# Start-up rework: half-width loading of the first modulation weights, a split first-chunk norm, earlier first projections, retuned task delays

A Trainium2 kernel in Tile, reviewed for correctness before it was run.

## The reference

~~~python
import math
import jax, jax.numpy as jnp
from jax import lax
import numpy as np
D_MODEL = 1024
BATCH = 1
SEQ = 1024
DEPTH = 2
DEC_BATCH = 8
DEC_SEQ = 1
PAST_LEN = 8192
PAGE_SIZE = 128
H_RET = 4
RET_DK = 128
RET_DV = 128
RET_W = H_RET * RET_DV
RET_CHUNK = 128
GM_GROUPS = 4
GM_CH = 128
GM_W = GM_GROUPS * GM_CH
GMLP_CHUNK = 128
MIX_W = RET_W + GM_W
IN_W = 4 * RET_W + 2 * GM_W
D_FF = 2048
CONV_W = 3
ROPE_BASE = 10000.0
EPS = 1e-6
kernel_name = "hybrid_retention_gmlp_convffn_step"
def rmsnorm(x, g):
    xf = x.astype(jnp.float32)
    r = lax.rsqrt(jnp.mean(xf * xf, axis=-1, keepdims=True) + EPS)
    return (xf * r).astype(x.dtype) * g
def modulate(h, shift, scale):
    return h * (1.0 + scale[:, None, :]) + shift[:, None, :]
def rope(x, pos):
    half = x.shape[-1] // 2
    freqs = jnp.exp(-math.log(ROPE_BASE) * jnp.arange(half, dtype=jnp.float32) / half)
    ang = pos.astype(jnp.float32)[:, None] * freqs[None, :]
    cos = jnp.cos(ang)[None, :, None, :]
    sin = jnp.sin(ang)[None, :, None, :]
    xf = x.astype(jnp.float32)
    x1, x2 = xf[..., :half], xf[..., half:]
    return jnp.concatenate([x1 * cos - x2 * sin, x1 * sin + x2 * cos], axis=-1)
def retention(q, k, v, s0):
    B, L, H, _ = q.shape
    C = RET_CHUNK if L % RET_CHUNK == 0 else L
    n = L // C
    lg = jnp.log1p(-jnp.exp2(-5.0 - jnp.arange(H, dtype=jnp.float32)))
    i = jnp.arange(C, dtype=jnp.float32)
    diff = i[:, None] - i[None, :]
    dmask = jnp.where(diff[None] >= 0.0,
                      jnp.exp(jnp.maximum(diff, 0.0)[None] * lg[:, None, None]), 0.0)
    q_dec = jnp.exp((i[:, None] + 1.0) * lg[None, :])
    k_dec = jnp.exp((C - 1.0 - i)[:, None] * lg[None, :])
    chunk_dec = jnp.exp(C * lg)
    def to_chunks(t):
        return t.reshape(B, n, C, H, t.shape[-1]).swapaxes(0, 1)
    def step(S, inp):
        qc, kc, vc = inp
        att = jnp.einsum('bihd,bjhd->bhij', qc, kc) * dmask[None]
        o = (jnp.einsum('bhij,bjhe->bihe', att, vc)
             + jnp.einsum('bihd,bhde->bihe', qc, S) * q_dec[None, :, :, None])
        S = (chunk_dec[None, :, None, None] * S
             + jnp.einsum('bjhd,bjhe->bhde', kc * k_dec[None, :, :, None], vc))
        return S, o
    S, o = lax.scan(step, s0, (to_chunks(q), to_chunks(k), to_chunks(v)))
    return o.swapaxes(0, 1).reshape(B, L, H, -1), S
def chunk_gmlp(u, v, w_s, b_s, ln_g):
    B, L, _ = u.shape
    vg = v.reshape(B, L, GM_GROUPS, GM_CH).astype(jnp.float32)
    mu = jnp.mean(vg, axis=-1, keepdims=True)
    var = jnp.mean(jnp.square(vg - mu), axis=-1, keepdims=True)
    vn = (vg - mu) * lax.rsqrt(var + EPS) * ln_g.astype(jnp.float32).reshape(GM_GROUPS, GM_CH)
    C = GMLP_CHUNK if L % GMLP_CHUNK == 0 else L
    n = L // C
    mask = jnp.tril(jnp.ones((C, C), dtype=bool))
    W = jnp.where(mask[None], w_s[:, :C, :C].astype(jnp.float32), 0.0)
    s = (jnp.einsum('gij,bnjgc->bnigc', W, vn.reshape(B, n, C, GM_GROUPS, GM_CH))
         + b_s[:, :C].astype(jnp.float32).T[None, None, :, :, None])
    out = u.astype(jnp.float32) * s.reshape(B, L, GM_W)
    return out.astype(u.dtype), vn.reshape(B, L, GM_W).astype(u.dtype)
def causal_dwconv(a, buf, w, b):
    L = a.shape[1]
    full = jnp.concatenate([buf.astype(a.dtype), a], axis=1)
    out = b + sum(full[:, t:t + L, :] * w[t] for t in range(CONV_W))
    return out, full[:, -(CONV_W - 1):, :]
def layer(x, c, pos, s_ret, conv_buf, w_ada, b_ada, g_mix, w_in, ret_gn_gain, gmlp_ln_gain,
          w_s, b_s, w_out, g_ffn, w_up, conv_w, conv_b, w_down):
    B, L, _ = x.shape
    mod = jax.nn.silu(c) @ w_ada + b_ada
    sh1, sc1, gt1, sh2, sc2, gt2 = jnp.split(mod, 6, axis=-1)
    h = modulate(rmsnorm(x, g_mix), sh1, sc1)
    p = h @ w_in
    q, k, v, g, u, vv = jnp.split(p, [RET_W, 2 * RET_W, 3 * RET_W, 4 * RET_W, 4 * RET_W + GM_W], axis=-1)
    q = rope(q.reshape(B, L, H_RET, RET_DK), pos)
    k = rope(k.reshape(B, L, H_RET, RET_DK), pos) * (RET_DK ** -0.5)
    v = v.reshape(B, L, H_RET, RET_DV).astype(jnp.float32)
    o, s_new = retention(q, k, v, s_ret.astype(jnp.float32))
    mu = jnp.mean(o, axis=-1, keepdims=True)
    var = jnp.mean(jnp.square(o - mu), axis=-1, keepdims=True)
    o = (o - mu) * lax.rsqrt(var + EPS) * ret_gn_gain.astype(jnp.float32).reshape(H_RET, RET_DV)
    o_ret = (jax.nn.silu(g.astype(jnp.float32)) * o.reshape(B, L, RET_W)).astype(x.dtype)
    o_gm, v_rows = chunk_gmlp(jax.nn.gelu(u), jax.nn.gelu(vv), w_s, b_s, gmlp_ln_gain)
    mix = jnp.concatenate([o_ret, o_gm], axis=-1) @ w_out
    x = x + gt1[:, None, :] * mix
    h2 = modulate(rmsnorm(x, g_ffn), sh2, sc2)
    a, buf_new = causal_dwconv(h2 @ w_up, conv_buf, conv_w, conv_b)
    f = jax.nn.silu(a[..., :D_FF]) * a[..., D_FF:]
    x = x + gt2[:, None, :] * (f @ w_down)
    return x, s_new.astype(s_ret.dtype), buf_new, v_rows
def setup_inputs(seed: int = 0) -> dict:
    key = jax.random.key(seed)
    ks = jax.random.split(key, 24)
    def nrm(k, shape, s):
        return jax.random.normal(k, shape, jnp.float32) * s
    D = D_MODEL
    return {
        "x_prompt": nrm(ks[0], (BATCH, SEQ, D), 1.0),
        "x_sample": nrm(ks[1], (DEC_BATCH, DEC_SEQ, D), 1.0),
        "state_ret": nrm(ks[2], (DEPTH, DEC_BATCH, H_RET, RET_DK, RET_DV), 0.5),
        "state_conv": nrm(ks[3], (DEPTH, DEC_BATCH, CONV_W - 1, 2 * D_FF), 1.0),
        "c_prompt": nrm(ks[4], (BATCH, D), 1.0),
        "c_sample": nrm(ks[5], (DEC_BATCH, D), 1.0),
        "w_ada": nrm(ks[6], (DEPTH, D, 6 * D), D ** -0.5),
        "b_ada": nrm(ks[7], (DEPTH, 6 * D), 0.01),
        "g_mix": 1.0 + nrm(ks[8], (DEPTH, D), 0.01),
        "w_in": nrm(ks[9], (DEPTH, D, IN_W), D ** -0.5),
        "ret_gn_gain": 1.0 + nrm(ks[10], (DEPTH, RET_W), 0.01),
        "gmlp_ln_gain": 1.0 + nrm(ks[11], (DEPTH, GM_W), 0.01),
        "w_s": nrm(ks[12], (DEPTH, GM_GROUPS, GMLP_CHUNK, GMLP_CHUNK), GMLP_CHUNK ** -0.5),
        "b_s": 1.0 + nrm(ks[13], (DEPTH, GM_GROUPS, GMLP_CHUNK), 0.1),
        "w_out": nrm(ks[14], (DEPTH, MIX_W, D), MIX_W ** -0.5),
        "g_ffn": 1.0 + nrm(ks[15], (DEPTH, D), 0.01),
        "w_up": nrm(ks[16], (DEPTH, D, 2 * D_FF), D ** -0.5),
        "conv_w": nrm(ks[17], (DEPTH, CONV_W, 2 * D_FF), CONV_W ** -0.5),
        "conv_b": nrm(ks[18], (DEPTH, 2 * D_FF), 0.01),
        "w_down": nrm(ks[19], (DEPTH, D_FF, D), D_FF ** -0.5),
        "g_final": 1.0 + nrm(ks[20], (D,), 0.01),
    }
def reference(x_prompt, x_sample, state_ret, state_conv, c_prompt, c_sample, w_ada, b_ada, g_mix,
              w_in, ret_gn_gain, gmlp_ln_gain, w_s, b_s, w_out, g_ffn, w_up, conv_w, conv_b,
              w_down, g_final):
    pos_p = jnp.arange(SEQ, dtype=jnp.int32)
    pos_s = PAST_LEN + jnp.arange(DEC_SEQ, dtype=jnp.int32)
    nb = x_prompt.shape[0]
    xp, xs = x_prompt, x_sample
    ret_p, conv_p, ret_s, conv_s, v_s = [], [], [], [], []
    for l in range(DEPTH):
        params = (w_ada[l], b_ada[l], g_mix[l], w_in[l], ret_gn_gain[l], gmlp_ln_gain[l], w_s[l],
                  b_s[l], w_out[l], g_ffn[l], w_up[l], conv_w[l], conv_b[l], w_down[l])
        s0 = jnp.zeros((nb, H_RET, RET_DK, RET_DV), jnp.float32)
        b0 = jnp.zeros((nb, CONV_W - 1, 2 * D_FF), xp.dtype)
        xp, sp, bp, _ = layer(xp, c_prompt, pos_p, s0, b0, *params)
        xs, ss, bs, vs = layer(xs, c_sample, pos_s, state_ret[l], state_conv[l], *params)
        ret_p.append(sp); conv_p.append(bp); ret_s.append(ss); conv_s.append(bs); v_s.append(vs)
    y_prompt = rmsnorm(xp, g_final)
    y_sample = rmsnorm(xs, g_final)
    new_ret_prompt = jnp.stack(ret_p)
    new_conv_prompt = jnp.stack(conv_p)
    new_ret_sample = jnp.stack(ret_s)
    new_conv_sample = jnp.stack(conv_s)
    new_gmlp_v_sample = jnp.stack(v_s)
    return (y_prompt, y_sample, new_ret_prompt, new_conv_prompt, new_ret_sample, new_conv_sample, new_gmlp_v_sample)
_drawn_inputs = setup_inputs
def setup_inputs(seed=0):
    import zlib
    import numpy as np
    out = dict(_drawn_inputs(seed))
    spreads = {}
    factors = {'g_mix': 5.33,
     'ret_gn_gain': 8.0,
     'gmlp_ln_gain': 5.633,
     'g_ffn': 5.493,
     'conv_b': 7.856,
     'g_final': 5.91}
    for name, (base, spread) in spreads.items():
        noise = np.random.default_rng([zlib.crc32(name.encode()), seed]).standard_normal(out[name].shape)
        drawn = base * np.exp(spread * noise) if base else spread * noise
        out[name] = __import__('jax').numpy.asarray(drawn.astype(out[name].dtype))
    for name, factor in factors.items():
        out[name] = (out[name] * factor).astype(out[name].dtype)
    return out
~~~

## The kernel before

This version passed the check below.

Parts that the change does not touch are left out, as marked.

~~~python
from contextlib import ExitStack
import concourse.bass as bass
import concourse.tile as tile
from concourse import mybir
from concourse._compat import with_exitstack
F32 = mybir.dt.float32
F32R = mybir.dt.float32r
I32 = mybir.dt.int32
ACTF = mybir.ActivationFunctionType
ALU = mybir.AluOpType
AX = mybir.AxisListType
DEPTH = 2
D = 1024
SEQ = 1024
NB = 8
T = SEQ + NB
CW = 344
NC3 = 3
KT = 8
DFF = 2048
EPS = 1e-6
PAST = 8192
SLOT = T + 2
NSLOT = 23
QW = CW // 4
RS = 64.0 / 9.0
GAMMA = [1.0 - 2.0 ** (-5.0 - h) for h in range(4)]
P_GMIX, P_GFFN, P_GN, P_LN, P_CW, P_CB, P_ADA, P_W00, P_B0, NPAR = 0, 8, 16, 20, 24, 120, 152, 200, 204, 208
OUT_GROUPS = ((0, 1, 4), (5, 2), (3, 6, 7))
DOWN_GROUPS = ((0, 1), (2, 3), (4, 5), (6, 7), (8, 9, 10), (11, 12), (13, 14, 15))
DOWN_AFTER = {2: 0, 4: 1, 6: 2, 8: 3, 11: 4, 15: 5}
GROUPS3 = ((0, 1, 2), (3, 4, 5), (6, 7))
ORDER = (2, 0, 1)
RAW = 2
BUDGET = 2
ADA = (1, 0, 2, 3, 4, 5)
KB = 1.31
# ... lines 38 to 73 left out
):
    nc = tc.nc
    cp = ctx.enter_context(tc.tile_pool(name="const", bufs=1))
    lp = ctx.enter_context(tc.tile_pool(name="layer", bufs=1))
    tp = ctx.enter_context(tc.tile_pool(name="slots", bufs=NSLOT))
    sp = ctx.enter_context(tc.tile_pool(name="small", bufs=2))
    pb = ctx.enter_context(tc.tile_pool(name="pbank", bufs=8, space=bass.MemoryType.PSUM))
    dp = ctx.enter_context(tc.tile_pool(name="dram", bufs=2, space=bass.MemoryType.DRAM))
    side = Side()
    count = [0]
    def slot(name, dt=F32):
        count[0] += 1
        return tp.tile([128, SLOT], dt, tag="t", name=f"{name}_{count[0]}")
    def bank(name):
        count[0] += 1
        return pb.tile([128, 512], F32, tag="bank", name=f"{name}_{count[0]}")
    def big():
        return bank("big")
    def sps():
        return bank("side")
    def small(shape, name, bufs=2):
        count[0] += 1
        return sp.tile(shape, F32, tag=name, name=f"{name}_{count[0]}", bufs=bufs)
    def v3(t, off=0):
        return t[:, off:off + T].rearrange("p (c n) -> p c n", c=NC3)
    ident = cp.tile([128, 128], F32, name="ident")
    ones_m = cp.tile([128, 32], F32, name="ones_m")
    qms = [cp.tile([128, 8, 32], F32, name=f"qm{i}") for i in range(1)]
    tri = cp.tile([128, 128], F32, name="tri")
    dec = cp.tile([128, 16], F32, name="dec")
    pars = cp.tile([128, DEPTH, NPAR], F32, name="pars")
    gf = cp.tile([128, 8], F32, name="gf")
    X = cp.tile([128, KT, T], F32, name="X")
    XS = cp.tile([128, KT, NB], F32, name="XS")
    ACS = cp.tile([128, KT, NB], F32, name="ACS")
    Hh = cp.tile([128, KT, T + 2], F32R, name="Hh")
    Hl = cp.tile([128, KT, T + 2], F32R, name="Hl")
    Hhf = Hh.bitcast(F32)
    vrows = cp.tile([128, DEPTH, 4, NB], F32, name="vrows")
    craw = slot("craw")[:, 0:256].rearrange("p (k b) -> p k b", k=KT)
    scond = cp.tile([128, KT, 32], F32, name="scond")
    pieces, units = [], []
    for l in range(DEPTH):
# ... lines 117 to 121 left out
        def group(g):
            return [w_in[l, 20 + g], w_in[l, 16 + g]]
        def rows(w, groups):
            o = 0
            for g in groups:
# ... lines 127 to 152 left out
    class Weights:
        def __init__(self):
            self.raw, self.split = {}, {}
            self.issued = self.started = self.done = self.n = self.unit = 0
        def issue(self, upto):
            while self.issued < min(upto, len(pieces)):
                t = slot("raw")
# ... lines 160 to 203 left out
    W = Weights()
    def mm3(out, whi, wlo, rhi, rlo, start, stop):
        nc.tensor.matmul(out, whi, rhi, start=start, stop=False)
        nc.tensor.matmul(out, whi, rlo, start=False, stop=False)
# ... lines 208 to 213 left out
    def unit(evac, R):
        u = W.get()
        a, b = None, small([128, 1], "wb", 4)
        for c in range(NC3):
            n, s = chunk(c, 2)
            ps = big()
            for k in range(KT):
                hi, lo = W.tile(u, k)
                mm3(ps[:, 0:n], hi, lo, Hh[:, k, s], Hl[:, k, s], k == 0, k == KT - 1)
                i = c * KT + k + 1
                if i in (3, 8, 21):
                    W.ahead()
                if i % 3 == 0 and i < NC3 * KT:
                    side.tick(KB)
            if c == 0:
                a = slot("row")
            if c == NC3 - 1:
                nc.scalar.activation(out=b, in_=ps[:, CW:CW + 1], func=ACTF.Copy)
            nc.vector.tensor_tensor(out=a[:, cols(c)], in0=ps[:, 0:CW], in1=R[:, cols(c)], op=ALU.mult)
        evac((a, b))
        side.tick(KB)
    def joint(evacs, norms, order, ready, R):
        u = W.get()
        ab = [(slot("row"), small([128, 1], "wb", 4)) for _ in evacs]
        for o, c in enumerate(order):
            n, s = chunk(c, 2)
            for i, (a, b) in enumerate(ab):
                ready(c, i)
                ps = big()
                for k in range(KT):
                    hi, lo = W.tile(u, i * 8 + k)
                    mm3(ps[:, 0:n], hi, lo, Hh[:, k, s], Hl[:, k, s], k == 0, k == KT - 1)
                    side.tick(KB / 3)
                nc.scalar.activation(out=a[:, cols(c)], in_=ps[:, 0:CW], func=ACTF.Copy)
                if c == NC3 - 1:
                    nc.scalar.activation(out=b, in_=ps[:, CW:CW + 1], func=ACTF.Copy)
                if (o, i) in ((1, 1), (2, 0)):
                    W.ahead()
        side.drain(*norms)
        for e, (a, b) in zip(evacs, ab):
            nc.vector.tensor_tensor(out=a[:, 0:T], in0=a[:, 0:T], in1=R[:, 0:T], op=ALU.mult)
            e((a, b))
    def partial(acts, gt, first):
        u = W.get(lazy=1)
        K = len(acts)
        for m in range(KT):
            i = 0
            for c in range(NC3):
                ps = big()
                for k, (ah, al) in enumerate(acts):
                    hi, lo = W.tile(u, m * K + k)
                    mm3(ps[:, 0:CW], hi, lo, ah[:, cols(c)], al[:, cols(c)], k == 0, k == K - 1)
                    i += 1
                    if i % 3 == 0 and i < NC3 * K:
                        side.tick(KB)
                x = X[:, m, cols(c)]
                nc.vector.scalar_tensor_tensor(
                    out=x, in0=ps[:, 0:CW], scalar=gt[:, m, 0:1], in1=x, op0=ALU.mult, op1=ALU.add)
            if first:
                nc.vector.tensor_copy(ACS[:, m], ps[:, CW - NB:CW])
            else:
                nc.vector.tensor_tensor(out=ACS[:, m], in0=ps[:, CW - NB:CW], in1=ACS[:, m], op=ALU.add)
            if m < 2 and W.done < u[-1] + 1:
                W.prepare()
            elif m >= 3:
                W.ahead()
            side.tick(KB)
    def rsqrt(x, y, t):
        tt, stt = nc.vector.tensor_tensor, nc.vector.scalar_tensor_tensor
        nc.vector.tensor_scalar(
            out=y.bitcast(I32), in0=x.bitcast(I32), scalar1=-0.5, scalar2=float(0x5F1FFFF9),
            op0=ALU.mult, op1=ALU.add)
        tt(out=t, in0=y, in1=y, op=ALU.mult)
        stt(out=t, in0=t, scalar=-0.703952253, in1=x, op0=ALU.mult, op1=ALU.mult)
        stt(out=y, in0=t, scalar=0.703952253 * 2.38924456, in1=y, op0=ALU.add, op1=ALU.mult)
        tt(out=t, in0=y, in1=y, op=ALU.mult)
        tt(out=t, in0=t, in1=x, op=ALU.mult)
        stt(out=t, in0=t, scalar=-10.0 / 3.0, in1=t, op0=ALU.add, op1=ALU.mult)
        stt(out=y, in0=t, scalar=5.0, in1=y, op0=ALU.add, op1=ALU.mult)
    def squares(c, ms, hold, add=True):
        n = CW if c < 2 else CW - NB
        t = v3(slot("sq"))
        o, x = t[:, 0:len(ms), 0:n], X[:, ms[0]:ms[-1] + 1, c * CW:c * CW + n]
        nc.scalar.activation(out=o, in_=x, func=ACTF.Square)
        hold.append(t)
        if add and len(hold) == 2:
            a, b = hold
            nc.vector.tensor_tensor(out=a[:, :, 0:n], in0=a[:, :, 0:n], in1=b[:, :, 0:n], op=ALU.add)
    def add_squares(c, hold, gate=None):
        n = CW if c < 2 else CW - NB
        a, _, d = hold
        tt = nc.vector.tensor_tensor
        tt(out=a[:, 0:2, 0:n], in0=a[:, 0:2, 0:n], in1=d[:, 0:2, 0:n], op=ALU.add)
        if c == 2:
            if gate is not None:
                g = small([128, KT, NB], "gs")
                tt(out=g, in0=ACS, in1=gate[:, :, 1:9], op=ALU.mult)
                tt(out=XS, in0=XS, in1=g, op=ALU.add)
            q = small([128, KT, NB], "gs")
            nc.scalar.activation(out=q, in_=XS, func=ACTF.Square)
            for j, ms in enumerate(((0, 1, 2), (3, 4, 5), (6, 7))):
                nc.vector.tensor_reduce(
                    out=a[:, j, n:CW], in_=q[:, ms[0]:ms[-1] + 1].rearrange("p m b -> p b m"), axis=AX.X, op=ALU.add)
        return [a[:, 0], a[:, 1], a[:, 2]]
    def inv_rms(rows):
        ps = sps()
        for i, a in enumerate(rows):
            for j in range(4):
                nc.tensor.matmul(
                    ps[32 * j:32 * j + 32, 0:QW], ones_m, a[:, j * QW:(j + 1) * QW], start=(i == 0),
                    stop=(i == len(rows) - 1), tile_position=(0, 32 * j))
        w = small([128, 3, QW], "rw", 1)
        nc.vector.tensor_scalar(
            out=w[:, 0], in0=ps[:, 0:QW], scalar1=EPS * RS, scalar2=None, op0=ALU.add)
        rsqrt(w[:, 0], w[:, 1], w[:, 2])
        return w[:, 1]
    def spread(w, js=range(4)):
        r = sps()
        for j in js:
            nc.tensor.matmul(
                r[:, j * QW:(j + 1) * QW], ident[:, 32 * j:32 * j + 1].to_broadcast([128, 128]), w,
                start=True, stop=True)
        return r
    def to_dram(w):
        rd = dp.tile([4, QW], F32, tag="rd", name=f"rd{count[0]}")
        nc.gpsimd.dma_start(out=rd, in_=w[0:128:32])
        return rd
    def from_dram(o, rd):
        nc.sync.dma_start(out=o, in_=rd.rearrange("j n -> (j n)")[0:o.shape[1]].partition_broadcast(128))
    def columns(B):
        b, t = B[:, :, 0:1].to_broadcast([128, KT, 2]), slice(T, T + 2)
        nc.scalar.activation(out=Hh[:, :, t], in_=b, func=ACTF.Copy)
        nc.vector.tensor_tensor(out=Hl[:, :, t], in0=b, in1=Hhf[:, :, t], op=ALU.subtract)
    def scaled(c, ms, A, late):
        n = CW if c < 2 else CW - NB
        s = slice(c * CW, c * CW + n)
        for m in ms:
            a, x = A[:, m, 0:1], X[:, m, s]
            nc.scalar.activation(out=Hh[:, m, s], in_=x, func=ACTF.Copy, scale=a)
            late.append(lambda x=x, a=a, m=m: nc.vector.scalar_tensor_tensor(
                out=Hl[:, m, s], in0=x, scalar=a, in1=Hhf[:, m, s], op0=ALU.mult, op1=ALU.subtract))
    def norm(c, hold, R, A, B, gate=None, dma=True, wait=0):
        n = CW if c < 2 else CW - NB
        if wait:
            yield wait
        rows = add_squares(c, hold, gate)
        yield 5 if wait else 4
        w = inv_rms(rows)
        yield 4
        if dma:
            rd = to_dram(w)
        if c == 2 or not dma:
            r = spread(w, (3,) if dma else range(4))
        yield 1
        o = R[:, c * CW:c * CW + n]
        if dma:
            from_dram(o, rd)
        else:
            nc.scalar.activation(out=o, in_=r[:, 0:n], func=ACTF.Copy)
        if c == 2:
            q = small([128, KT, NB], "gs")
            ss = slice(SEQ, T)
            rb = r[:, CW - NB:CW].unsqueeze(1).to_broadcast([128, KT, NB])
            nc.vector.tensor_tensor(out=q, in0=XS, in1=rb, op=ALU.mult)
            nc.vector.tensor_tensor(out=q, in0=q, in1=A[:, :, 1:9], op=ALU.mult)
            nc.vector.tensor_tensor(out=q, in0=q, in1=B[:, :, 1:9], op=ALU.add)
            nc.scalar.activation(out=Hh[:, :, ss], in_=q, func=ACTF.Copy)
            nc.vector.tensor_tensor(out=Hl[:, :, ss], in0=q, in1=Hhf[:, :, ss], op=ALU.subtract)
    def norm_out(c, hold, xg, g, out, gate=None):
        n = CW if c < 2 else CW - NB
        s = slice(c * CW, c * CW + n)
        last = c == ORDER[-1]
        if last:
            rows = [t[:, j] for t, ms in zip(hold, GROUPS3) for j in range(len(ms))]
        else:
            rows = add_squares(c, hold, gate)
            yield 4
        w = inv_rms(rows)
        yield 3.5
        r = spread(w)
        rs = slot("rs")[:, 0:CW]
        nc.scalar.activation(out=rs, in_=r[:, 0:CW], func=ACTF.Copy)
        for ms in GROUPS3:
            if ms[0] == 0:
                t = xg
                for j, m in enumerate(ms):
                    nc.gpsimd.tensor_tensor(out=t[:, j, 0:n], in0=t[:, j, 0:n], in1=rs[:, 0:n], op=ALU.mult)
            else:
                t = v3(slot("nt"))
                for j, m in enumerate(ms):
                    nc.vector.scalar_tensor_tensor(
                        out=t[:, j, 0:n], in0=X[:, m, s], scalar=g[:, m:m + 1], in1=r[:, 0:n],
                        op0=ALU.mult, op1=ALU.mult)
            q = nc.scalar if last and ms[0] == 0 else nc.sync
            q.dma_start(out=out[:, ms[0]:ms[-1] + 1, s], in_=t[:, 0:len(ms), 0:n])
            if ms[0] == 0 and c == 2:
                q = small([128, KT, NB], "gs")
                rb = r[:, CW - NB:CW].unsqueeze(1).to_broadcast([128, KT, NB])
                nc.vector.tensor_tensor(out=q, in0=XS, in1=rb, op=ALU.mult)
                nc.gpsimd.tensor_tensor(
                    out=q, in0=q, in1=g.unsqueeze(2).to_broadcast([128, KT, NB]), op=ALU.mult)
                nc.sync.dma_start(out=out[:, :, SEQ:T], in_=q)
            if not last:
                yield 1
    def rows_scale():
        R = slot("R")
        nc.gpsimd.memset(R[:, SEQ:T], 1.0)
        return R
    def final_partial(acts, gt, A, B=None, out=None):
        u = W.get(lazy=1)
        K = len(acts)
        norms = []
        R = None
        if out is None:
            R = rows_scale()
            columns(B)
        for o, c in enumerate(ORDER):
            n = CW if c < 2 else CW - NB
            s = slice(c * CW, (c + 1) * CW)
            hold, late = [], []
            for ms in GROUPS3:
                pss = {}
                mk = [(m, k) for m in ms for k in range(K)]
                if o == 0 and ms[0] == 0:
                    mk.sort(key=lambda q: q[1])
                for i, (m, k) in enumerate(mk):
                    hi, lo = W.tile(u, m * K + k)
# ... lines 441 to 470 left out
            norms.append(side.add(
                norm(c, hold, R, A, B, gate, wait=(0, 9, 5)[o]) if out is None else norm_out(c, hold, xg, A, out, gate),
                after=norms[-1:] if out is None and o < 2 else (), prio=0))
        return R, norms
    class Ada:
        def __init__(self, l, mod):
            self.l, self.mod, self.raw, self.i = l, mod, {}, 0
        def issue(self, upto):
            while self.i < min(upto, 48):
                t = slot("ada")
                nc.sync.dma_start(out=t[:, 0:1024], in_=w_ada[self.l, ADA[self.i // 8], self.i % 8])
                self.raw[self.i] = t
                self.i += 1
        def part(self, p, ahead, by=2):
            mod = self.mod
            first = ADA.index(p) * 8
# ... lines 487 to 522 left out
    mod = cp.tile([128, 7, 8, 9], F32, name="mod")
# ... lines 524 to 527 left out
    def halves(src, evac):
# ... lines 529 to 532 left out
        for hf, ps in enumerate(pss):
            evac(hf, ps)
    def row_norm(rows, extra, y, qd=None):
        st, mv = small([128, 9, 6], "st"), small([128, 9, 2], "mv")
        f, x, t = [small([128, 9], nm) for nm in ("fac", "facx", "fact")]
# ... lines 538 to 541 left out
        for q in range(9):
            nc.vector.bn_aggr(out=mv[:, q], in_=st[:, q])
        k = 0 if qd is None else 8
        nc.vector.tensor_scalar(
            out=x[:, k:9], in0=mv[:, k:9, 1], scalar1=RS, scalar2=EPS * RS, op0=ALU.mult, op1=ALU.add)
        if qd is not None:
            nc.vector.tensor_scalar(
                out=x[:, 0:8], in0=mv[:, 0:8, 1], scalar1=qd[0], scalar2=EPS * RS, op0=ALU.mult, op1=ALU.add)
        rsqrt(x, f, t)
        if qd is not None:
            nc.vector.tensor_scalar(out=f[:, 0:8], in0=f[:, 0:8], scalar1=qd[1], scalar2=None, op0=ALU.mult)
        yield y[1]
        for q, r in enumerate(parts):
            nc.vector.tensor_scalar(
                out=r, in0=r, scalar1=mv[:, q, 0:1], scalar2=f[:, q:q + 1], op0=ALU.subtract, op1=ALU.mult)
    class Head:
# ... lines 558 to 560 left out
        def rope_evac(self, ps, name):
            q, b = ps
            sw = slot(name + "s")
            nc.scalar.activation(out=q[:, 0:T], in_=q[:, 0:T], func=ACTF.Identity, bias=b)
            nc.scalar.activation(out=sw[0:64, 0:T], in_=q[64:128, 0:T], func=ACTF.Copy)
            nc.scalar.activation(out=sw[64:128, 0:T], in_=q[0:64, 0:T], func=ACTF.Copy)
            self.sw = sw
            return q
# ... lines 569 to 588 left out
        def task_v(self):
            self.vt = slot("vt")
            yield 3
            def ev(hf, ps):
                nc.scalar.activation(out=self.vt[:, hf * 512:(hf + 1) * 512], in_=ps, func=ACTF.Copy)
            ps = sps()
            nc.tensor.transpose(ps[0:8, 0:128], self.v[:, SEQ:T], ident)
            halves(self.v, ev)
            vs = small([8, 128], "tok")
            nc.scalar.activation(out=vs, in_=ps[0:8, 0:128], func=ACTF.Copy, scale=128.0 ** -0.5)
            yield 1
            vd = dp.tile([8, 128], F32, tag="vd", name=f"vd{self.l}{self.h}")
            nc.gpsimd.dma_start(out=vd, in_=vs)
            self.S0 = slot("S0")
            nc.gpsimd.dma_start(
                out=self.S0[:, 0:1024].rearrange("p (b e) -> p b e", b=8), in_=s_ret[self.l, self.h])
            yield 5.5
            self.vb = slot("vb")
            nc.sync.dma_start(
                out=self.vb[:, 0:1024], in_=vd.rearrange("b e -> (b e)").partition_broadcast(128))
        def task_k(self, sw):
            h = self.h
            yield 3
            self.rope(self.k, sw)
            kt = slot("kt")
            yield 5
            def ev(hf, ps):
                nc.scalar.activation(
                    out=kt[:, hf * 512:(hf + 1) * 512], in_=ps, func=ACTF.Identity, scale=dec[:, h:h + 1])
            halves(self.k, ev)
            yield 4
            vb = self.vb[:, 0:1024]
            vb8 = vb.rearrange("p (b e) -> p b e", b=8)
            nc.gpsimd.tensor_tensor(
                out=vb8, in0=vb8, in1=self.k[:, SEQ:T].unsqueeze(2).to_broadcast([128, 8, 128]), op=ALU.mult)
            self.S = slot("S")
            S = self.S[:, 0:1024].rearrange("p (c e) -> p c e", c=8)
            pss = [sps(), sps()]
            for q in range(8):
                t = slice(q * 128, (q + 1) * 128)
                nc.tensor.matmul(
                    pss[q // 4][:, q % 4 * 128:(q % 4 + 1) * 128], kt[:, t], self.vt[:, t], start=True, stop=True)
            for hf, ps in enumerate(pss):
                for q in range(4):
                    c = hf * 4 + q
                    kv = ps[:, q * 128:(q + 1) * 128]
                    if c == 0:
                        nc.vector.tensor_copy(S[:, 0], kv)
                    else:
                        nc.vector.scalar_tensor_tensor(
                            out=S[:, c], in0=S[:, c - 1], scalar=GAMMA[h] ** 128, in1=kv, op0=ALU.mult, op1=ALU.add)
            yield 3.5
# ... lines 641 to 646 left out
        def task_q(self, sw):
# ... lines 648 to 653 left out
            at = slot("at")
            pss = [sps(), sps()]
            for q in range(8):
                t = slice(q * 128, (q + 1) * 128)
                nc.tensor.matmul(
                    pss[q // 4][:, q % 4 * 128:(q % 4 + 1) * 128], self.k[:, t], self.q[:, t], start=True, stop=True)
            for hf, ps in enumerate(pss):
                nc.vector.scalar_tensor_tensor(
                    out=at[:, hf * 512:(hf + 1) * 512].rearrange("p (c i) -> p c i", c=4),
                    in0=ps.rearrange("p (c i) -> p c i", c=4), scalar=dec[:, 12 + h:13 + h],
                    in1=tri.unsqueeze(1).to_broadcast([128, 4, 128]), op0=ALU.mult, op1=ALU.mult)
            ps = sps()
            for b in range(8):
                j = b // 2
                nc.tensor.matmul(
                    ps[32 * j:32 * j + 32, 0:128], qm[:, b], self.S0[:, b * 128:(b + 1) * 128],
                    start=(b % 2 == 0), stop=(b % 2 == 1), tile_position=(0, 32 * j))
            self.os = small([128, 128], "os")
            nc.scalar.activation(out=self.os, in_=ps[:, 0:128], func=ACTF.Copy)
            yield 3.5
            self.o = slot("o")
            pss = [sps(), sps()]
            for c in range(8):
                t = slice(c * 128, (c + 1) * 128)
                out = pss[c // 4][:, c % 4 * 128:(c % 4 + 1) * 128]
                nc.tensor.matmul(out, at[:, t], self.vt[:, t], start=True, stop=(c == 0))
                if c:
                    nc.tensor.matmul(out, self.q[:, t], self.S[:, (c - 1) * 128:c * 128], start=False, stop=True)
            for hf, ps in enumerate(pss):
                nc.scalar.activation(out=self.o[:, hf * 512:(hf + 1) * 512], in_=ps, func=ACTF.Copy)
            yield 1
            yield 0.3
            yield from row_norm(self.o, self.os, (2, 1), (dec[:, 8 + h:9 + h], dec[:, 4 + h:5 + h]))
            yield 4.5
        def task_o(self):
# ... lines 689 to 692 left out
            def ev(hf, ps):
                s = slice(hf * 512, (hf + 1) * 512)
                nc.vector.scalar_tensor_tensor(
                    out=mix[:, s], in0=ps, scalar=gain, in1=self.g[:, s], op0=ALU.mult, op1=ALU.mult)
# ... lines 697 to 704 left out
    class Group:
# ... lines 706 to 718 left out
        def task_v(self):
# ... lines 720 to 722 left out
            def ev(hf, ps):
                nc.scalar.activation(out=self.vn[:, hf * 512:(hf + 1) * 512], in_=ps, func=ACTF.Copy)
            ps = sps()
            nc.tensor.transpose(ps[:, 0:128], self.vv[:, T - 128:T], ident)
            halves(self.vv, ev)
            vr = small([128, 128], "os")
            nc.scalar.activation(out=vr, in_=ps[:, 0:128], func=ACTF.Copy)
            yield 0.8
            yield from row_norm(self.vn, vr, (1, 4.5))
            yield 5.5
            ps = sps()
            nc.tensor.transpose(ps[:, 0:128], vr, ident)
            self.ss = small([128, 8], "ss")
            vo = vrows[:, l, g]
            nc.vector.tensor_scalar(out=vo, in0=ps[:, 120:128], scalar1=col(l, P_LN + g), scalar2=None, op0=ALU.mult)
# ... lines 738 to 740 left out
        def task_s(self):
            l, g = self.l, self.g
            mix = slot("mix")
            yield 1
            pss = [sps(), sps()]
            for q in range(8):
                t = slice(q * 128, (q + 1) * 128)
                nc.tensor.matmul(
                    pss[q // 4][:, q % 4 * 128:(q % 4 + 1) * 128], self.vn[:, t], self.wst[:, g], start=True, stop=True)
            for hf, ps in enumerate(pss):
                s = slice(hf * 512, (hf + 1) * 512)
                nc.vector.scalar_tensor_tensor(
                    out=mix[:, s].rearrange("p (c i) -> p c i", c=4), in0=ps.rearrange("p (c i) -> p c i", c=4),
                    scalar=col(l, P_LN + g), in1=self.bsb[:, g].unsqueeze(1).to_broadcast([128, 4, 128]),
                    op0=ALU.mult, op1=ALU.add)
            yield 2.5
# ... lines 757 to 759 left out
    class Ffn:
# ... lines 761 to 766 left out
        def conv(self, ps, i):
# ... lines 768 to 773 left out
            nc.scalar.activation(
                out=c[:, 0:T], in_=a[:, 0:T], func=ACTF.Identity, scale=w[2], bias=col(l, P_CB + i))
            nc.scalar.activation(out=self.acol[:, i], in_=a[:, SEQ - 2:T], func=ACTF.Copy)
            return a, c
        def taps(self, ac, i):
            a, c = ac
            w = [col(self.l, P_CW + 32 * t + i) for t in range(3)]
            for off, wt in ((1, w[1]), (2, w[0])):
                nc.vector.scalar_tensor_tensor(
                    out=c[:, off:off + T], in0=a[:, 0:T], scalar=wt, in1=c[:, off:off + T],
                    op0=ALU.mult, op1=ALU.add)
                yield 1.5
            nc.vector.scalar_tensor_tensor(
                out=c[:, SEQ:T], in0=a[:, SEQ:T], scalar=w[2], in1=self.cbs[:, i], op0=ALU.mult, op1=ALU.add)
            return c
        def evac_a(self, ps, p):
            ac = self.conv(ps, p)
            def rest():
                yield 3
                self.c1 = yield from self.taps(ac, p)
                nc.scalar.activation(out=self.c1[:, 0:T], in_=self.c1[:, 0:T], func=ACTF.Silu)
            self.first = side.add(rest())
        def evac_b(self, ps, p):
            ac = self.conv(ps, 16 + p)
            def rest():
                yield 5
                c1, c2 = self.c1, (yield from self.taps(ac, 16 + p))
                yield 4
                nc.vector.tensor_tensor(out=c2[:, 0:T], in0=c2[:, 0:T], in1=c1[:, 0:T], op=ALU.mult)
                hi, lo = slot("ahi", F32R), slot("alo", F32R)
                nc.scalar.activation(out=hi[:, 0:T], in_=c2[:, 0:T], func=ACTF.Copy)
                yield 2.5
                nc.vector.tensor_tensor(
                    out=lo[:, 0:T], in0=c2[:, 0:T], in1=hi.bitcast(F32)[:, 0:T], op=ALU.subtract)
                self.f[p] = (hi, lo)
            self.tasks[p] = side.add(rest(), after=[self.first])
        def evacs(self, p):
            return [lambda ps: self.evac_a(ps, p), lambda ps: self.evac_b(ps, p)]
    with tc.manual_schedule():
        nc.sync.dma_start(out=craw, in_=cT)
        nc.gpsimd.dma_start(out=ident, in_=ident_d)
        nc.gpsimd.dma_start(out=pars, in_=par.rearrange("l p n -> p l n"))
        nc.gpsimd.dma_start(out=tri, in_=cmask)
        nc.gpsimd.dma_start(out=dec, in_=cdec)
        for t in qms:
            nc.gpsimd.memset(t, 0.0)
        nc.gpsimd.dma_start(out=gf, in_=gfin)
        nc.gpsimd.dma_start(out=XS, in_=xT[:, :, SEQ:T])
        nc.vector.memset(ones_m, RS / D)
        nc.scalar.activation(out=scond, in_=craw, func=ACTF.Silu)
        def load_x(c, ms=slice(0, KT)):
            s = slice(c * CW, (c + 1) * CW)
            nc.sync.dma_start(out=X[:, ms, s], in_=xT[:, ms, s])
        A, B = mods[0][1], mods[0][0]
        for ms in GROUPS3:
            load_x(0, slice(ms[0], ms[-1] + 1))
        W.issue(2)
        adas[0].issue(8)
        load_x(1)
        load_x(2)
        R = rows_scale()
        holds = [[], [], []]
        ns = [norm(c, holds[c], R, A, B, dma=False) for c in range(NC3)]
        def operands(c):
            for ms in GROUPS3:
                late = []
                scaled(c, ms, A, late)
                for f in late:
                    f()
        def chunk_squares(c):
            for ms in GROUPS3:
                squares(c, ms, holds[c])
        def steps(g, n=1):
            for _ in range(n):
                next(g, None)
        wm = slot("wm", F32R)
        nc.vector.tensor_copy(wm[:, 0:512], ones_m[:, 0:1].to_broadcast([128, 512]))
        wps = sps()
        def warm(n):
            for _ in range(n):
                nc.tensor.matmul(wps, wm[:, 0:128], wm[:, 0:512], start=True, stop=True)
        warm(4)
        chunk_squares(0)
        W.prepare()
        W.prepare()
        steps(ns[0])
        scale = adas[0].part(1, 8, 1)
        for n in (4, 2, 2, 2, 2, 2, 2, 2, 3, 0):
            next(scale, None)
            warm(n)
        steps(scale)
        warm(6)
        W.issue(3)
        adas[0].issue(16)
        shift = adas[0].part(0, 8)
        u = list(W.get())
        ab = [(slot("row"), small([128, 1], "wb", 4)) for _ in range(2)]
        operands(0)
        operands(1)
        chunk_squares(2)
        steps(ns[2])
        W.prepare()
        u += list(W.get())
        def first(c, i, between=None):
            n, s = chunk(c, 2)
            ps = big()
            a, b = ab[i]
            for k in range(KT):
                if between is not None:
                    between(k)
                hi, lo = W.tile(u, i * 8 + k)
                mm3(ps[:, 0:n], hi, lo, Hh[:, k, s], Hl[:, k, s], k == 0, k == KT - 1)
            nc.scalar.activation(out=a[:, cols(c)], in_=ps[:, 0:CW], func=ACTF.Copy)
            if c == NC3 - 1:
                nc.scalar.activation(out=b, in_=ps[:, CW:CW + 1], func=ACTF.Copy)
        first(0, 0)
        first(0, 1)
        operands(2)
        first(1, 0)
        first(1, 1)
        steps(ns[2])
        ab.append((slot("row"), small([128, 1], "wb", 4)))
        first(0, 2)
        steps(shift, 5)
        steps(ns[2])
        steps(ns[0])
        def meanwhile(k):
            if k == 3:
                steps(shift, 2)
                steps(ns[2])
                columns(B)
                chunk_squares(1)
                steps(ns[1])
        first(1, 2, meanwhile)
        steps(ns[0])
        W.high()
        first(2, 0)
        steps(ns[0])
        steps(ns[1])
        W.low()
        first(2, 1)
        steps(ns[1], 2)
        def scaled_rows(i):
            a, _ = ab[i]
            nc.vector.tensor_tensor(out=a[:, 0:T], in0=a[:, 0:T], in1=R[:, 0:T], op=ALU.mult)
            return ab[i]
        for l in range(DEPTH):
            mod = mods[l]
            gt1, gt2 = mod[2], mod[5]
            cos, sin = slot("cos"), slot("sin")
            nc.sync.dma_start(out=cos[:, 0:T], in_=rope[0])
            nc.sync.dma_start(out=sin[:, 0:T], in_=rope[1])
            wst = lp.tile([128, 4, 128], F32, tag="la", name=f"wst{l}")
            bsb = lp.tile([128, 4, 128], F32, tag="lb", name=f"bsb{l}")
            nc.sync.dma_start(out=wst, in_=wsT[l])
            nc.sync.dma_start(out=bsb, in_=bs[l].partition_broadcast(128))
            heads = [Head(l, h, R, cos, sin) for h in range(4)]
            grps = [Group(l, g, R, wst, bsb) for g in range(4)]
# ... lines 932 to 939 left out
            if l == 0:
                ev[0](scaled_rows(0))
                ev[1](scaled_rows(1))
                first(2, 2, lambda k: side.tick(KB / 3))
                ev[2](scaled_rows(2))
                del ev[:3]
            else:
                joint(ev[:2], norms, ORDER, lambda c, i: side.drain(norms[0]), R)
                del ev[:2]
# ... lines 949 to 952 left out
            if l == 0:
                for p in range(2, 6):
                    ada_t[p] = side.add(adas[0].part(p, 2), after=list(ada_t.values())[-1:], prio=2)
            run_units(ev)
            run_units(heads[1].evacs())
            run_units(grps[0].evacs())
            run_units(grps[1].evacs())
            if l == 0:
                side.drain(ada_t[2])
            partial(mixes(OUT_GROUPS[0]), gt1, True)
            for h in (2, 3):
                run_units(heads[h].evacs())
            for g in (2, 3):
                run_units(grps[g].evacs())
            partial(mixes(OUT_GROUPS[1]), gt1, False)
            a = mixes(OUT_GROUPS[2])
            if l == 0:
# ... lines 970 to 974 left out
            cbs = lp.tile([128, 32, 8], F32, tag="la", name=f"cbs{l}")
            acol = lp.tile([128, 32, 10], F32, tag="lb", name=f"acol{l}")
# ... lines 977 to 1005 left out
def kernel(**inputs):
# ... lines 1007 to 1013 left out
    L = DEPTH
# ... lines 1015 to 1020 left out
    def cols(w):
        m = w.shape[2] // 128
        return w.reshape(L, 8, 128, m, 128).transpose(0, 3, 2, 1, 4).reshape(L, m, 128, 1024)
    def rows(w, groups):
        t = w.reshape(L, -1, 128, 8, 128)
        o = np.concatenate([t[:, list(g)].transpose(0, 3, 1, 2, 4).reshape(L, -1, 128, 128) for g in groups], 1)
# ... lines 1027 to 1062 left out
    for name, v in ins.items():
        v = np.ascontiguousarray(v)
        arrays[f"in_{name}"] = v
        args.append(nc.dram_tensor(f"in_{name}", v.shape, _mybir.dt.from_np(v.dtype), kind="ExternalInput").ap())
    for name, shape in outs.items():
        args.append(nc.dram_tensor(f"out_{name}", shape, F32, kind="ExternalOutput").ap())
# ... lines 1069 to 1085 left out
~~~

## The change

The change shortens the start of layer 0. The first modulation matrix arrives in two column halves, so that half of the scale vector, and the first projection matmuls that need it, can start while the other half is still being multiplied. The squares of chunk 0 use the part of `X` that chunk 1 will fill later, which saves three work slots, and the loads of chunks 1 and 2 are issued after the modulation weights. The chunk 0 norm is cut into five short steps that are placed between matmuls, and several delays of the background tasks are retuned.

~~~diff
--- before.py
+++ after.py
@@ -289,11 +289,11 @@
         tt(out=t, in0=y, in1=y, op=ALU.mult)
         tt(out=t, in0=t, in1=x, op=ALU.mult)
         stt(out=t, in0=t, scalar=-10.0 / 3.0, in1=t, op0=ALU.add, op1=ALU.mult)
         stt(out=y, in0=t, scalar=5.0, in1=y, op0=ALU.add, op1=ALU.mult)
-    def squares(c, ms, hold, add=True):
+    def squares(c, ms, hold, add=True, t=None):
         n = CW if c < 2 else CW - NB
-        t = v3(slot("sq"))
+        t = v3(slot("sq")) if t is None else t
         o, x = t[:, 0:len(ms), 0:n], X[:, ms[0]:ms[-1] + 1, c * CW:c * CW + n]
         nc.scalar.activation(out=o, in_=x, func=ACTF.Square)
         hold.append(t)
         if add and len(hold) == 2:
@@ -315,14 +315,18 @@
                 nc.vector.tensor_reduce(
                     out=a[:, j, n:CW], in_=q[:, ms[0]:ms[-1] + 1].rearrange("p m b -> p b m"), axis=AX.X, op=ALU.add)
         return [a[:, 0], a[:, 1], a[:, 2]]
     def inv_rms(rows):
+        return root(sums(rows))
+    def sums(rows):
         ps = sps()
         for i, a in enumerate(rows):
             for j in range(4):
                 nc.tensor.matmul(
                     ps[32 * j:32 * j + 32, 0:QW], ones_m, a[:, j * QW:(j + 1) * QW], start=(i == 0),
                     stop=(i == len(rows) - 1), tile_position=(0, 32 * j))
+        return ps
+    def root(ps):
         w = small([128, 3, QW], "rw", 1)
         nc.vector.tensor_scalar(
             out=w[:, 0], in0=ps[:, 0:QW], scalar1=EPS * RS, scalar2=None, op0=ALU.add)
         rsqrt(w[:, 0], w[:, 1], w[:, 2])
@@ -356,9 +360,9 @@
         n = CW if c < 2 else CW - NB
         if wait:
             yield wait
         rows = add_squares(c, hold, gate)
-        yield 5 if wait else 4
+        yield 6.5 if wait else 4
         w = inv_rms(rows)
         yield 4
         if dma:
             rd = to_dram(w)
@@ -615,9 +619,9 @@
             def ev(hf, ps):
                 nc.scalar.activation(
                     out=kt[:, hf * 512:(hf + 1) * 512], in_=ps, func=ACTF.Identity, scale=dec[:, h:h + 1])
             halves(self.k, ev)
-            yield 4
+            yield 7.5
             vb = self.vb[:, 0:1024]
             vb8 = vb.rearrange("p (b e) -> p b e", b=8)
             nc.gpsimd.tensor_tensor(
                 out=vb8, in0=vb8, in1=self.k[:, SEQ:T].unsqueeze(2).to_broadcast([128, 8, 128]), op=ALU.mult)
@@ -795,11 +799,11 @@
             self.first = side.add(rest())
         def evac_b(self, ps, p):
             ac = self.conv(ps, 16 + p)
             def rest():
-                yield 5
+                yield 3.5
                 c1, c2 = self.c1, (yield from self.taps(ac, 16 + p))
-                yield 4
+                yield 2.5
                 nc.vector.tensor_tensor(out=c2[:, 0:T], in0=c2[:, 0:T], in1=c1[:, 0:T], op=ALU.mult)
                 hi, lo = slot("ahi", F32R), slot("alo", F32R)
                 nc.scalar.activation(out=hi[:, 0:T], in_=c2[:, 0:T], func=ACTF.Copy)
                 yield 2.5
@@ -827,14 +831,29 @@
         A, B = mods[0][1], mods[0][0]
         for ms in GROUPS3:
             load_x(0, slice(ms[0], ms[-1] + 1))
         W.issue(2)
-        adas[0].issue(8)
-        load_x(1)
-        load_x(2)
+        halves_t = [slot("ada") for _ in range(KT)]
+        for h in range(2):
+            for k, t in enumerate(halves_t):
+                hs = slice(h * 512, (h + 1) * 512)
+                nc.sync.dma_start(out=t[:, hs], in_=w_ada[0, 1, k][:, hs])
+        adas[0].i = KT
         R = rows_scale()
         holds = [[], [], []]
-        ns = [norm(c, holds[c], R, A, B, dma=False) for c in range(NC3)]
+        for ms in GROUPS3:
+            squares(0, ms, holds[0], t=X[:, ms[0]:ms[-1] + 1, CW:2 * CW])
+        def norm0():
+            rows = add_squares(0, holds[0])
+            yield
+            ps = sums(rows)
+            yield
+            w = root(ps)
+            yield
+            r = spread(w)
+            yield
+            nc.scalar.activation(out=R[:, 0:CW], in_=r[:, 0:CW], func=ACTF.Copy)
+        ns = [norm0()] + [norm(c, holds[c], R, A, B, dma=False) for c in (1, 2)]
         def operands(c):
             for ms in GROUPS3:
                 late = []
                 scaled(c, ms, A, late)
@@ -851,30 +870,80 @@
         wps = sps()
         def warm(n):
             for _ in range(n):
                 nc.tensor.matmul(wps, wm[:, 0:128], wm[:, 0:512], start=True, stop=True)
-        warm(4)
-        chunk_squares(0)
+        def piece(ps, h, k):
+            for j in range(4):
+                nc.tensor.matmul(
+                    ps[32 * j:32 * j + 32, 0:128], scond[:, k, :],
+                    halves_t[k][:, h * 512 + j * 128:h * 512 + (j + 1) * 128], start=(k == 0), stop=(k == KT - 1),
+                    tile_position=(0, 32 * j))
+        def half_out(ps):
+            t = small([128, 256], "adat", 1)[:, 0:128]
+            nc.scalar.activation(out=t, in_=ps[:, 0:128], func=ACTF.Copy)
+            return t
+        def half_scale(h, t):
+            ms = range(4 * h, 4 * h + 4)
+            hs = slice(4 * h, 4 * h + 4)
+            ps = sps()
+            nc.tensor.transpose(ps[:, 0:128], t, ident)
+            b0 = P_ADA + KT + 4 * h
+            nc.vector.tensor_tensor(
+                out=A[:, hs], in0=ps[:, 0:128].rearrange("p (j b) -> p j b", j=4)[:, :, 0:9],
+                in1=pars[:, 0, b0:b0 + 4].unsqueeze(2).to_broadcast([128, 4, 9]), op=ALU.add)
+            nc.vector.scalar_tensor_tensor(
+                out=A[:, hs], in0=A[:, hs], scalar=1.0,
+                in1=pars[:, 0, P_GMIX + 4 * h:P_GMIX + 4 * h + 4].unsqueeze(2).to_broadcast([128, 4, 9]),
+                op0=ALU.add, op1=ALU.mult)
+            for m in ms:
+                late = []
+                scaled(0, [m], A, late)
+                late[0]()
+        warm(42)
         W.prepare()
         W.prepare()
         steps(ns[0])
-        scale = adas[0].part(1, 8, 1)
-        for n in (4, 2, 2, 2, 2, 2, 2, 2, 3, 0):
-            next(scale, None)
-            warm(n)
-        steps(scale)
-        warm(6)
+        ph = [sps(), sps()]
+        for k in range(KT):
+            piece(ph[0], 0, k)
+            warm(1)
+        load_x(1)
+        load_x(2)
         W.issue(3)
         adas[0].issue(16)
         shift = adas[0].part(0, 8)
         u = list(W.get())
         ab = [(slot("row"), small([128, 1], "wb", 4)) for _ in range(2)]
-        operands(0)
+        t = half_out(ph[0])
+        piece(ph[1], 1, 0)
+        half_scale(0, t)
+        piece(ph[1], 1, 1)
+        piece(ph[1], 1, 2)
+        pu = [big(), big()]
+        def first0(i, k):
+            hi, lo = W.tile(u, i * 8 + k)
+            mm3(pu[i][:, 0:CW], hi, lo, Hh[:, k, 0:CW], Hl[:, k, 0:CW], k == 0, k == KT - 1)
+        for k in range(4):
+            first0(0, k)
+            piece(ph[1], 1, 3 + k)
+            if k == 1:
+                steps(ns[0])
+        first0(1, 0)
+        piece(ph[1], 1, 7)
+        t = half_out(ph[1])
+        first0(1, 1)
+        half_scale(1, t)
+        first0(1, 2)
+        first0(1, 3)
         operands(1)
         chunk_squares(2)
         steps(ns[2])
         W.prepare()
         u += list(W.get())
+        for i in range(2):
+            for k in range(4, KT):
+                first0(i, k)
+            nc.scalar.activation(out=ab[i][0][:, 0:CW], in_=pu[i][:, 0:CW], func=ACTF.Copy)
         def first(c, i, between=None):
             n, s = chunk(c, 2)
             ps = big()
             a, b = ab[i]
@@ -885,10 +954,8 @@
                 mm3(ps[:, 0:n], hi, lo, Hh[:, k, s], Hl[:, k, s], k == 0, k == KT - 1)
             nc.scalar.activation(out=a[:, cols(c)], in_=ps[:, 0:CW], func=ACTF.Copy)
             if c == NC3 - 1:
                 nc.scalar.activation(out=b, in_=ps[:, CW:CW + 1], func=ACTF.Copy)
-        first(0, 0)
-        first(0, 1)
         operands(2)
         first(1, 0)
         first(1, 1)
         steps(ns[2])
~~~

## The check

The check is the build for the chip, then a run in the instruction-level simulator with its race detector on. The run must end, and the outputs must be finite and agree with the reference within bounds. The ways it can end:

A. it passes
B. a data race: two accesses to the same memory (SBUF, PSUM or DRAM) that nothing orders, a PSUM bank conflict among them
C. a semaphore race: a wait that different increments can meet, or an increment or clear that is not ordered with a wait and can change what the wait sees
D. deadlock or hang: instructions wait on each other for ever, whether the build finds the cycle, the simulator stops, or the run times out
E. NaN or inf turns up in an output or on the way
F. wrong values: finite, but they differ from the reference by more than the check allows
G. a read of memory that was never written or still holds another tile's data, or an access out of bounds
H. the build refuses the kernel: no space, an operand or instruction that the hardware rules do not allow, or a check of the builder such as low-precision accumulation
I. the chip stops the program with an error

## The review, before the run

**Least trusted place: the chunk 0 squares kept in `X`.** `squares(0, ms, holds[0], t=X[:, ms[0]:ms[-1] + 1, CW:2 * CW])` puts the squares into chunk 1's columns of `X`. `add_squares` folds them in place and returns `[a[:, 0], a[:, 1], a[:, 2]]`. These are views of `X[:, 0..2, 344:688]`, not copies, so they must survive until `sums(rows)` has read them.

`norm0` has five segments: `add_squares`, `sums`, `root`, `spread`, and the copy into `R`. There are five calls of `steps(ns[0])`:
- call 1, after the two `W.prepare()` calls, runs `add_squares` and stops at the first `yield`;
- call 2, inside `for k in range(4)` at `k == 1`, runs `sums`;
- calls 3 to 5 come later and run the rest.

Between calls 1 and 2 stand `load_x(1)` and `load_x(2)`. `load_x(1)` writes `X[:, 0:8, 344:688]`, which covers all three rows. Dependencies follow the order in which the code writes the accesses. The DMA therefore waits for the vector adds, and the matmuls of `sums` wait for the DMA. There is no race, but `sums` reads raw chunk 1 input instead of sums of squares.

**What this does to the numbers.** `sums` gives RS/D times the sum of 384 signed normals. That is 0.00694 times a value with deviation 19.6, so deviation about 0.136, and about half the columns are negative. EPS·RS is negligible.

`rsqrt` starts with `-0.5 * bits + 0x5F1FFFF9` on the int32 view. For x between about -0.75 and -0.1875 the result lies in 0x7F800001..0x7FFFFFFF, which is a NaN pattern. That is about 8% of 344 columns, some 29 of them. Near x = -1 the seed is about 3e38 and its square overflows. Smaller negative x passes the int32 range.

The later steps keep the NaN. `spread` contracts over all 128 partitions, and 0·NaN also carries it to the other three quarters of the chunk. `R[:, 0:CW]` then scales q, k, v and the gates, so NaN reaches the retention state and `y_prompt`.

**Checked and found safe**
- Until `load_x(1)` the squares in `X` are ordered: ScalarE writes, VectorE adds, and chunk 0's source columns are disjoint.
- `halves_t`: two column-half DMAs fill 0:1024 of each tile, and `piece` reads only its own half. `adas[0].i = KT` keeps `issue(16)` from repeating tiles 0 to 7.
- `piece`: four 32-partition column tiles of one bank. Each quadrant has its own start at k = 0 and stop at k = 7, and the interleaved groups are in other banks.
- `half_scale`: the transpose gives (j, b) in the free dimension. The bias offset `P_ADA + KT + 4*h` and the gain offset agree with tiles 4h to 4h+3.
- `first0`: k 0 to 3 follow `half_scale(0)` and k 4 to 7 follow `half_scale(1)`. `pu` keeps two banks open, and each `ab` row's chunk 0 is evacuated once.
- PSUM: at the crowded point `pu` takes 2 banks, `ph[1]` 1, the transpose 1 and `sums` 1, which is below 8.
- SBUF slots at `adas[0].issue(16)`, assuming a hi/lo pair per prepared piece: `R` 1, splits 4, raws 2, halves 8, new ada 8. That is 23 of 23. It is tight, and the omitted `Weights` code could need one more, but the halves are released by PE work whose data is already loading.
- The changed delays in `norm`, `task_k` and `evac_b` only move tasks. `after=[self.first]` still orders `self.c1`.

The remaining doubt is whether a slot deadlock at build comes first, or whether the damage stays finite. The in-range NaN seeds do not depend on how the int32 conversion treats overflow.

A 2%, B 1%, C 0%, D 5%, E 82%, F 7%, G 1%, H 2%, I 0%.

Forecast: E

## The result

The version produced NaN or inf.

~~~text
NonfiniteError: rw_58_576 has 4928 nan elements, 44.76744186046512%
~~~

## The repair

A later version passed the same check. Against the failing version:

~~~diff
--- before.py
+++ after.py
@@ -835,19 +835,19 @@
         halves_t = [slot("ada") for _ in range(KT)]
         for h in range(2):
             for k, t in enumerate(halves_t):
                 hs = slice(h * 512, (h + 1) * 512)
                 nc.sync.dma_start(out=t[:, hs], in_=w_ada[0, 1, k][:, hs])
         adas[0].i = KT
         R = rows_scale()
         holds = [[], [], []]
         for ms in GROUPS3:
-            squares(0, ms, holds[0], t=X[:, ms[0]:ms[-1] + 1, CW:2 * CW])
+            squares(0, ms, holds[0])
         def norm0():
             rows = add_squares(0, holds[0])
             yield
             ps = sums(rows)
             yield
             w = root(ps)
             yield
             r = spread(w)
             yield
~~~

## Why

**The fault.** The squares of chunk 0 were placed in columns of `X` that a later load overwrites before they are read for the last time.

- `squares(0, ms, holds[0], t=X[:, ms[0]:ms[-1] + 1, CW:2 * CW])` writes them into chunk 1's columns of `X`.
- The first `steps(ns[0])` runs `add_squares(0, holds[0])`. It adds in place and returns `[a[:, 0], a[:, 1], a[:, 2]]`. These are views of `X[:, 0]`, `X[:, 1]` and `X[:, 2]`, columns 344 to 687.
- Next in code order comes `load_x(1)`, whose DMA writes all eight tiles of those columns.
- Only then, in the loop over `first0(0, k)` at `k == 1`, does the second `steps(ns[0])` run `ps = sums(rows)`.

Dependencies follow code order, so the DMA waits for the adds and the matmuls of `sums` wait for the DMA. Every access is ordered, but `sums` reads chunk 1's raw input.

**From there to the message.** `ones_m` holds RS/D = 0.00694. The "mean square" is therefore 0.00694 times a sum of 384 signed normals, with deviation about 0.136. About half of the columns come out negative, where a mean square cannot be. `EPS * RS` is about 7e-6 and does not help.

`rsqrt` seeds with `scalar1=-0.5, scalar2=float(0x5F1FFFF9)` on the int32 view. For negative x with magnitude bits `mag` the seed is 0x9F1FFFF9 - mag/2. Between about -0.75 and -0.1875 that is a float NaN pattern. For smaller magnitudes it exceeds 0x7FFFFFFF.

The tool's count fits. One row of `rw` is 128 × 86 = 11008 elements, and 4928 / 11008 = 44.767%. `sums` repeats each column over 32 partitions, and 4928 / 32 = 154 of 344 columns. That is close to half and far above the roughly 29 columns whose seed is NaN within range. It suggests that the int32 write clamps at 0x7FFFFFFF, itself a NaN pattern, so that nearly every negative column becomes NaN. A wrapped seed would be a small finite number.

**The repair.** `squares(0, ms, holds[0])` drops `t=`, so the squares go into their own tiles from `slot("sq")`. Tile keeps such a slot until its readers are done, and the load of chunk 1 no longer touches what `sums` reads. This cures the cause: the root again receives sums of squares, which are not negative. It costs the three slots that the change had saved.

The repair shows no other difference. The half-width weight loads, `half_scale`, `first0`, the five steps of `norm0`, the later place of the loads and the changed delays all remain in the passing version. None of them fails by itself: the place of `load_x(1)` and the cut between the steps of `norm0` mattered because the squares lay in `X`.

Keeping the squares in `X` and moving `load_x(1)` below the call that runs `sums` would also restore the order. That was not run.

**Not settled.** The report does not say which instruction was caught, nor whether the row was `w[:, 1]` or `w[:, 2]`. That `rw_58_576` belongs to chunk 0 follows from the repair and the arithmetic, not from its number, because some tile allocations are in lines left out. Clamping is inferred from the count alone.

## On a chip

Yes, by the code: the same ordered sequence would have the chip take the root of sums of raw inputs, so chunk 0's scales would be wrong. Whether they would be NaN in the same columns depends on how the chip converts an out-of-range value to int32, which nothing shown states.

## The review in hindsight

The review named the cause and the letter. The deciding step was to treat the return value of `add_squares` as "views of `X[:, 0..2, 344:688]`, not copies" and then to number the `steps(ns[0])` calls. That put `load_x(1)` between the call that adds and the call that sums. It also saw that ordered accesses make this a value fault, not a race.

One count was only a lower bound. It gave "about 8% of 344 columns, some 29 of them" for the seeds that are NaN within the int32 range, which is right for that range, while the run shows 154 in all. It noted that "Smaller negative x passes the int32 range" but did not follow that case. Clamping to 0x7FFFFFFF gives another NaN pattern, which would make nearly the whole negative half NaN, as its own "about half the columns are negative" allowed.

Its prediction that NaN reaches the state and `y_prompt` was not tested, since the reported tile is the `rw` scratch of the root itself.

## What to carry to other kernels

When scratch data borrows a part of a buffer that is to be filled later, list every read of it, including reads through views returned by helpers and carried across a generator's yields. Then check that the last read stands before the fill in code order. Automatic dependencies order the accesses as written, so a fill written too early gives clean synchronisation and wrong data. A bit-trick root can turn wrongly signed input into NaN, so a NaN in its scratch tile is a reason to check what was summed before it.
